# A change to a kernel

A Trainium2 kernel in raw Bass. Each change is traced through the code before it is run; then its result is given, and at the end why.

## The inputs

From the reference program:

~~~python
D_MODEL = 1024
BATCH = 1
SEQ = 512
DEPTH = 2
N_HEADS = 16
HEAD_DIM = D_MODEL // N_HEADS
D_FF = -(-8 * D_MODEL // (3 * 256)) * 256
N_A_LAYERS = DEPTH // 2
N_B_LAYERS = DEPTH - N_A_LAYERS
BLOCK = 128
ROPE_THETA = 10000.0
NORM_EPS = 1e-6
DILATED_BRANCHES = ((128, 1), (512, 4), (2048, 16))
DEPTH_2 = 1
CHUNK = 64
D_SHORT = D_MODEL
D_CONF = D_MODEL
SHORT_K = 3
CONF_K = 31
D_FF_2 = -(-8 * D_MODEL // (3 * 256)) * 256
N_MOD = 6
EPS = 1e-6
LN_EPS = 1e-5
SPLITS = (D_SHORT, 2 * D_SHORT, 3 * D_SHORT,
          3 * D_SHORT + D_CONF, 3 * D_SHORT + 2 * D_CONF,
          3 * D_SHORT + 2 * D_CONF + D_MODEL)
D_IN = 3 * D_SHORT + 2 * D_CONF + 2 * D_MODEL
_drawn_inputs = setup_inputs
def setup_inputs(seed=0):
    out = dict(first_inputs(seed))
    for name, value in second_inputs(seed + 1).items():
        if name != "x":
            out[name + "_2"] = value
    return out
def setup_inputs(seed=0):
    import zlib
    import numpy as np
    out = dict(_drawn_inputs(seed))
    spreads = {}
    factors = {'norm_mix': 3.285,
     'norm_kv': 8.0,
     'norm_ffn': 2.92,
     'norm_final': 2.728,
     'norm_mix_g_2': 3.016,
     'conv_conf_b_2': 27.103,
     'conf_ln_g_2': 51.937,
     'conf_ln_b_2': 183.037,
     'norm_ffn_g_2': 3.701}
    for name, (base, spread) in spreads.items():
        noise = np.random.default_rng([zlib.crc32(name.encode()), seed]).standard_normal(out[name].shape)
        drawn = base * np.exp(spread * noise) if base else spread * noise
        out[name] = __import__('jax').numpy.asarray(drawn.astype(out[name].dtype))
    for name, factor in factors.items():
        out[name] = (out[name] * factor).astype(out[name].dtype)
    return out
~~~

## The kernel

This version passes the check below. Parts that the changes do not touch are left out, as marked.

~~~python
from contextlib import ExitStack
import numpy as np
import concourse.bass as bass
from concourse import mybir
F32 = mybir.dt.float32
F32R = mybir.dt.float32r
BF16 = mybir.dt.bfloat16
ALU = mybir.AluOpType
ACT = mybir.ActivationFunctionType
P = 128
SEQ = 512
D = 1024
KD = D // P
# ... lines 14 to 21 left out
EPS = 1e-6
# ... lines 23 to 28 left out
U_FFN = (16, 66, 140)
U_CONF, U_SHORT, U_GA, U_GB, U_CO, U_OUT = 100, 108, 120, 128, 132, 136
ADA_TILES = PARTS[0] + KD + PARTS[1]
ROWS = 4
# ... lines 33 to 78 left out
def loop(eng, lo, hi, body, peel=False):
    if peel:
        body(lo)
        lo += 1
    with eng.Fori(lo, hi) as i:
        body(i)
def build_program(nc, x_t, const_d, vec_d, stream, ada_w, c_row, out_t):
    with ExitStack() as ctx:
        def sb(name, shape, dt=F32, stack=ctx):
            return stack.enter_context(nc.sbuf_tensor(name, shape, dt))
        def sem(name):
            return ctx.enter_context(nc.semaphore(name))
        h = sb("h", [P, KD, SEQ])
        xh, xl = sb("xh", [P, KD, SEQ], F32R), sb("xl", [P, KD, SEQ], F32R)
        yh, yl = sb("yh", [P, KD, SEQ], F32R), sb("yl", [P, KD, SEQ], F32R)
# ... lines 94 to 99 left out
        rstd = sb("rstd", [P, SEQ])
        ssum = sb("ssum", [P, SEQ])
# ... lines 102 to 133 left out
        csb, sgt = sb("csb", [P, SEQ]), sb("sgt", [P, SEQ])
# ... lines 135 to 137 left out
        O = ctx.enter_context(nc.psum_tensor("O", [P, SEQ], F32))
# ... lines 139 to 147 left out
        sq_ready, sq_added = sem("sq_ready"), sem("sq_added")
# ... lines 149 to 152 left out
        rstd_ready = sem("rstd_ready")
        wide, wide_rstd, wide_ln = sem("wide"), sem("wide_rstd"), sem("wide_ln")
# ... lines 155 to 161 left out
        x_hi, x_lo = sem("x_hi"), sem("x_lo")
# ... lines 163 to 176 left out
        ada_land = [sem(f"ada_land{s}") for s in range(ROWS)]
# ... lines 178 to 192 left out
            return ap.bitcast(F32)
        def tile(buf, n):
            return buf[:, n, :] if isinstance(n, int) else buf[:, bass.ds(n, 1), :].rearrange("p a s -> p (a s)")
        def col(buf, n):
            return buf[:, n:n + 1] if isinstance(n, int) else buf[:, bass.ds(n, 1)]
        ident = con[:, C_ID:C_ID + P]
# ... lines 199 to 207 stand in the diff
        FIRST = (U_CONF, U_FFN[2])
        POOL_OUT = 3
        LAST_FILL = ({0: 0, 2: 1, 10: 8, 13: 10, 15: 11, 24: 14}, {0: 0, 4: 3, 12: 8, 15: 10, 17: 11, 24: 14})
        WF = Z[3]
        FIRST_V = Z[3]
        first_sq = [sp[:, c, :] for c in range(BANKS)] + [ez[:, c, :] for c in range(KD - BANKS)]
        @block.sync
        def _(eng):
            def load(u, s):
                wait(eng, w_lo, 2 * (u - 1) + s + 1)
                g = 2 * u + s
                src = stream[g] if isinstance(g, int) else stream[bass.ds(g, 1)].rearrange("a p k c -> (a p) k c")
# ... lines 220 to 227 left out
            def load_ada(j, s):
                wait(eng, ada_sum, j - ROWS + 1)
                src = ada_w[j] if isinstance(j, int) else ada_w[bass.ds(j, 1)].rearrange("a p c -> (a p) c")
                eng.dma_start(araw[s][:, :], src).then_inc(ada_land[s], 16)
            at = 1
            for which in range(2):
                u, j = U_FFN[which], ADA_TILES * which
                with eng.Fori(at, u) as v:
                    load(v, 0)
                    load(v, 1)
                if which == 0:
                    eng.dma_start(cs[:, :], c_row).then_inc(in_c, 16)
                def beside_up(w):
                    for s in range(ROWS):
                        load(ROWS * w + u + s, 0)
                        load(ROWS * w + u + s, 1)
                        load_ada(ROWS * w + j + s, s)
                loop(eng, 0, PARTS[0] // ROWS, beside_up, peel=which == 0)
                u, j = u + PARTS[0], j + PARTS[0]
                with eng.Fori(0, KD // ROWS) as w:
                    for s in range(ROWS):
                        load(ROWS // 2 * w + u + s // 2, s % 2)
                        load_ada(ROWS * w + j + s, s)
# ... lines 251 to 276 left out
        def _(eng):
            def split_hi(u, s, behind=1):
                if isinstance(u, int) and u >= U_END:
                    return
                wait(eng, landed[s], 16 * (u + 1 - firsts[0]))
                wait(eng, used, 2 * (u - behind) + s + 1)
                eng.activation(wh[s][:, :, :], raw[s][:, :, :], ACT.Copy).then_inc(w_hi, 1)
# ... lines 284 to 287 left out
            def square(n, s, count, src, ready, value):
                wait_apart(eng, ready, value, passed)
                if not isinstance(count, int) or count > 1:
                    wait_apart(eng, sq_added, count - 1, passed)
# ... lines 292 to 314 left out
            def half_square(u, joint, rnd, s, half, second=False):
# ... lines 316 to 324 left out
                eng.wait_ge(sq_added, KD * rnd + n - 1)
# ... lines 326 to 330 left out
            def inverse_root(idx, rdx, total, out, eps, between, cols=slice(0, SEQ)):
                eng.wait_ge(wide, idx + 1)
                eng.activation(between[:, cols], total[:, cols], ACT.Ln, bias=epsc[:, eps:eps + 1],
                               scale=1.0 / D).then_inc(wide_ln, 1)
                eng.wait_ge(wide_ln, rdx + 1)
                eng.activation(out[:, cols], between[:, cols], ACT.Exp, scale=-0.5).then_inc(wide_rstd, 1)
            def attention(layer):
                base = PAIRS * layer
                def slot(i, par, gemm=True, attn=True):
# ... lines 340 to 371 left out
                    def values():
                        eng.wait_ge(v_tr, gp)
                        eng.activation(vn[:, :, :].rearrange("p b d -> p (b d)"), O[:, :], ACT.Copy).then_inc(v_nat, 1)
                    def out_hi():
                        wait_apart(eng, pv_done, gp, passed)
                        eng.activation(tile(yh, a), O[:, :], ACT.Copy).then_inc(o_hi, 1)
# ... lines 378 to 419 left out
                with eng.Fori(0, PAIRS // 2 - 1) as i:
# ... lines 421 to 427 left out
            def ffn(which, hid, last):
                u, f = U_FFN[which], FT * which
                for part, nt in enumerate(PARTS):
                    def unit(n, split=True):
                        v = n + u
                        if split:
                            split_hi(v + 1, 0)
                        if which < 2:
                            eng.wait_ge(evac[0], v + 1)
                            eng.activation(si[:, :], gs[:, :], ACT.Silu).then_inc(silu, 1)
                            split_hi(v + 1, 1)
                            wait_apart(eng, a_raw, n + f + 1, passed)
                            eng.activation(tile(hid, n), af[:, :], ACT.Copy).then_inc(a_hi, 1)
                        else:
                            eng.wait_ge(used, 2 * v + 1)
                            eng.wait_ge(evac[1], v)
                            eng.activation(sgt[:, :], G[0][:, :], ACT.Silu).then_inc(evac[0], 1)
                            if split:
                                split_hi(v + 1, 1)
                            wait_apart(eng, evac[1], v + 1, passed)
                            eng.activation(tile(hid, n), csb[:, :], ACT.Copy).then_inc(a_hi, 1)
                    j = ADA_TILES * which + (PARTS[0] + KD) * part
                    if which == 2 and part == 0:
                        unit(0, False)
# ... lines 452 to 461 stand in the diff
                    u, f, j = u + nt, f + nt, j + nt
                    if part < len(PARTS) - 1:
                        with eng.Fori(0, KD // ROWS) as w:
                            for s in range(ROWS):
                                split_hi(ROWS // 2 * w + u + s // 2 + 1, s % 2)
                                if which < 2 and part == 0:
                                    sum_ada(ROWS * w + j + s, s)
                    else:
                        last(u)
                    u += KD // 2
# ... lines 472 to 484 left out
            eng.preload_act_table_set("natural_log_exp_and_others")
            split_hi(0, 0)
            eng.wait_ge(in_vec, 16)
            for n in range(KD):
                if n == 4:
                    split_hi(0, 1)
                eng.wait_ge(in_h[n], 16)
                eng.activation(xh[:, n, :], h[:, n, :], ACT.Copy,
                               scale=vec[:, V_MIX0 + n:V_MIX0 + n + 1]).then_inc(x_hi, 1)
# ... lines 494 to 506 stand in the diff
                residual(u, Q_FIN, fin=True, pairs=KD // 2 - 1)
            ffn(1, yh, last_of_first)
            for s in range(2):
                split_first(U_CONF, s)
            firsts[0] += 1
            for s in range(2):
# ... lines 513 to 517 left out
            inverse_root(W_MIXA, R_MIXA, O, rstd, 1, csb, HALVES[0])
            modulated(0, 0, M_SH1, xh, pairs=(0,))
            half_square(U_CONF - 1, J_MIX, Q_FIN, 1, 1, second=True)
            half_square(U_CONF - 1, J_MIX, Q_FIN, 1, 1)
            modulated(0, 0, M_SH1, xh, pairs=(1, 2, 3))
            inverse_root(W_MIXB, R_MIXB, O, rstd, 1, csb, HALVES[1])
            modulated(0, 1, M_SH1, xh)
            eng.wait_ge(w_hi, 2 * (U_CONF + 1) + 1)
            split_hi(U_CONF + 1, 1, behind=2)
            inverse_root(W_FINB, R_FIN, Z[4], WF, 0, csb)
# ... lines 528 to 532 left out
            with eng.Fori(U_CONF + 1, U_CONF + KD) as u:
                split_hi(u + 1, 0)
                gate_conf(u)
                split_hi(u + 1, 1)
            with eng.Fori(0, KD // 2) as i:
                for par in range(2):
# ... lines 539 to 542 left out
                    split_hi(u + 1, s)
# ... lines 544 to 546 left out
                    eng.activation(csb[:, :], G[s][:, :], ACT.Copy).then_inc(evac[s], 1)
                    for j in (1, 2):
                        u, s = step(j)
                        split_hi(u + 1, s)
                    wait_apart(eng, evac[s], u + 1, passed)
                    eng.activation(tile(yh, 2 * i + par), sq[0][:, :], ACT.Copy).then_inc(s_hi, 1)
# ... lines 553 to 568 left out
            def ln_hi(n):
# ... lines 570 to 573 left out
                eng.activation(yh[:, n, :], acc[:, n, :], ACT.Copy).then_inc(u_hi, 1)
# ... lines 575 to 593 left out
            with eng.Fori(U_CO, U_CO + KD // 2) as u:
                for s in range(2):
# ... lines 596 to 598 left out
                    eng.activation(tile(xh, n), tmp[s][:, :], ACT.Copy).then_inc(mix_hi, 1)
# ... lines 600 to 613 left out
            eng.wait_ge(w_hi, 2 * (U_FFN[2] + 1) + 1)
# ... lines 615 to 626 left out
        def _(eng):
            def split_lo(u, s):
                if isinstance(u, int) and u >= U_END:
                    return
                eng.wait_ge(w_hi, 2 * u + s + 1)
                eng.tensor_tensor(wl[s][:, :, :], raw[s][:, :, :], f32(wh[s][:, :, :]), ALU.subtract).then_inc(w_lo, 1)
# ... lines 633 to 652 left out
            def operand_lo(hi, lo, n, gain, hi_sem, lo_sem, count):
                eng.wait_ge(hi_sem, count + 1)
# ... lines 655 to 674 left out
            def statistic(idx, eps, between=None):
                r = idx - (idx > S_MEAN)
                eng.wait_ge(stat, idx + 1)
                eng.tensor_scalar(var4[:, :], O[:, 0:NB], 1.0 / D, eps, ALU.mult, ALU.add).then_inc(var_ready, 1)
                eng.wait_ge(root_ready, r + 1)
                eng.tensor_tensor(tmp[0][:, :].rearrange("p (b t) -> p b t", b=NB),
                                  ident.unsqueeze(1).to_broadcast([P, NB, P]),
                                  root4[:, :].unsqueeze(2).to_broadcast([P, NB, P]), ALU.mult).then_inc(diag_ready, 1)
                if between is not None:
                    split_lo(*between)
                eng.wait_ge(spread, r + 1)
                eng.tensor_copy(rstd[:, :], O[:, :]).then_inc(rstd_ready, 1)
            def attention(layer):
                base = PAIRS * layer
                def slot(i, par, gemm=True, attn=True):
# ... lines 690 to 697 left out
                    def project(j, split=True):
# ... lines 699 to 713 left out
                        else:
                            bank = FIRST_V if layer == 0 and not attn and j == 2 else G[s]
                            eng.tensor_tensor(qkv[j][:, :], bank[:, :], rstd[:, :], ALU.mult).then_inc(evac[s], 1)
                        if split:
                            split_step(j)
                    def leave_a(c):
                        eng.wait_ge(stay_ready, BANKS * a + c + 1)
                        for o, w in ((0, 384), (384, 128)) if c < 2 else ((0, 256), (256, 256)) if c == 2 else ((0, SEQ),):
                            part = stay[:, c, o:o + w][:, ::-1]
# ... lines 723 to 755 left out
                    def out_lo():
                        eng.wait_ge(o_hi, gp)
                        eng.tensor_tensor(tile(yl, a), O[:, :], f32(tile(yh, a)), ALU.subtract).then_inc(o_lo, 1)
                    if layer == 0:
# ... lines 760 to 770 left out
                        if not attn:
                            split_step(0)
                            eng.wait_ge(wide_rstd, W_IN + 1)
# ... lines 774 to 805 left out
                with eng.Fori(0, PAIRS // 2 - 1) as i:
# ... lines 807 to 809 left out
                slot(PAIRS // 2, 0, gemm=False)
            def ffn(which, last):
                u, f = U_FFN[which], FT * which
                for part, nt in enumerate(PARTS):
                    def hidden(v, split=True):
                        n = v - u
                        if which < 2:
# ... lines 817 to 824 stand in the diff
                            split_lo(v + 1, 1)
                        else:
                            if split:
                                split_lo(v + 1, 0)
                            eng.wait_ge(used, 2 * v + 2)
                            eng.wait_ge(evac[0], v + 1)
                            eng.wait_ge(a_lo, n + f)
                            eng.tensor_tensor(csb[:, :], G[1][:, :], sgt[:, :], ALU.mult).then_inc(evac[1], 1)
                            split_lo(v + 1, 1)
                    if which == 2 and part == 0:
                        hidden(u, False)
                        loop(eng, u + 1, u + nt, hidden)
                    else:
                        loop(eng, u, u + nt, hidden, peel=which < 2 and part == 0)
                    u, f = u + nt, f + nt
                    if part < len(PARTS) - 1:
                        residual(u, gate=M_G2 if which == 2 else None)
                    else:
                        last(u)
                    u += KD // 2
            def modulated(rnd, half, gm, shift, hi, lo, between=None):
                r, cols = KD // 2 * (2 * rnd + half), HALVES[half]
                def scaled(bank, n):
                    eng.scalar_tensor_tensor(bank[:, cols], h[:, n, cols], gmc[:, gm + n:gm + n + 1], rstd[:, cols],
# ... lines 849 to 854 left out
                for i in range(KD // 2):
# ... lines 856 to 861 left out
                    if i == 0 and between is not None:
                        half_residual(*between)
                even_lo(KD // 2 - 1)
            def joint(u, j, rnd, root, gate, gm, shift, hi, lo):
# ... lines 866 to 870 left out
                for half in range(2):
                    eng.wait_ge(wide_rstd, root + half + 1)
                    modulated(rnd, half, gm, shift, hi, lo, between=None if half else (u, j, 1, 1, gate))
                    if half == 0:
                        split_lo(u + 2, 0)
            chain = Z
            def taps(t, part, parts):
                for k in range(-(-CONF_K * part // parts), -(-CONF_K * (part + 1) // parts)):
# ... lines 879 to 888 left out
            def conv_end(t):
# ... lines 890 to 893 left out
                eng.tensor_tensor(ssum[:, :], ssum[:, :], tile(acc, t), ALU.add).then_inc(tap_d, 1)
            split_lo(0, 0)
            for n in range(KD):
                if n == 6:
                    split_lo(0, 1)
                operand_lo(xh, xl, n, vec[:, V_MIX0 + n:V_MIX0 + n + 1], x_hi, x_lo, n)
            for n in range(1, KD):
                eng.wait_ge(sq_ready, n + 1)
                if n > 1:
                    eng.wait_ge(sq_added, n - 1)
                eng.tensor_tensor(ssum[:, :], first_sq[0] if n == 1 else ssum[:, :], first_sq[n],
                                  ALU.add).then_inc(sq_added, 2 if n == KD - 1 else 1)
            eng.wait_ge(in_con, 16)
            for dst, c in ((idb, C_ID), (maskb, C_MASK)):
# ... lines 908 to 915 stand in the diff
            eng.wait_ge(ada_sum, half)
            eng.tensor_tensor(modc[:, 0:half], adac[:, 0:half], vec[:, V_ADA:V_ADA + half], ALU.add).then_inc(modc_ready, 1)
# ... lines 918 to 931 stand in the diff
                                  ALU.add).then_inc(modc_ready, 1)
                eng.wait_ge(modc_ready, 2)
                for at, scale, gain in ((0, M_SC1, V_MIX2), (KD, M_SC2, V_FFN2)):
                    eng.scalar_tensor_tensor(gmc[:, at:at + KD], modc[:, scale:scale + KD], 1.0, vec[:, gain:gain + KD],
                                             ALU.add, ALU.mult).then_inc(gmc_ready, 1)
                eng.wait_ge(gmc_ready, 1)
                eng.tensor_tensor(gmc[:, 0:KD], gmc[:, 0:KD], vec[:, V_FIN:V_FIN + KD], ALU.mult).then_inc(gmc_ready, 1)
                residual(u, pairs=KD // 2 - 1)
            ffn(1, last_of_first)
# ... lines 941 to 944 left out
            joint(U_CONF - 1, J_MIX, 0, R_MIXA, None, 0, M_SH1, xh, xl)
            eng.wait_ge(wide_rstd, R_FIN + 1)
# ... lines 947 to 958 left out
            loop(eng, 0, 2, conf, peel=True)
            eng.wait_ge(evac[1], U_CONF + KD)
            def short(i):
                t = i + 2
                for par in range(2):
# ... lines 964 to 974 left out
                    eng.tensor_tensor(cv[:, PADS:], G[s][:, :], csb[:, :], ALU.mult).then_inc(evac[s], 1)
# ... lines 976 to 993 left out
                    eng.tensor_tensor(tile(yl, n), sq[0][:, :], f32(tile(yh, n)), ALU.subtract).then_inc(s_lo, 1)
                conv_end(t)
            loop(eng, 0, KD // 2, short, peel=True)
# ... lines 997 to 1011 left out
            def add_deviation(n):
                eng.wait_ge(sq_ready, KD * Q_VAR + n + 1)
                if n == 1:
                    eng.tensor_tensor(Z[0][:, :], sq[0][:, :], sq[1][:, :], ALU.add).then_inc(sq_added, 2)
                else:
                    eng.wait_ge(sq_added, KD * Q_VAR + n)
                    eng.tensor_tensor((Z[0] if n < KD - 1 else ssum)[:, :], Z[0][:, :], sq[n % 2][:, :],
                                      ALU.add).then_inc(sq_added, 1)
            eng.wait_ge(stat, S_MEAN + 1)
            eng.tensor_scalar(tmp[0][:, :], O[:, :], 1.0 / D, None, ALU.mult).then_inc(var_ready, 1)
            eng.wait_ge(var_ready, S_MEAN + 1)
            for n in range(3):
                centre(n)
            gate_a(KD - 1)
            for n in range(3, KD):
                centre(n)
                if n < KD - 1:
                    add_deviation(n - 2)
# ... lines 1030 to 1036 stand in the diff
                eng.tensor_tensor(yl[:, n, :], acc[:, n, :], f32(yh[:, n, :]), ALU.subtract).then_inc(u_lo, 1)
            ahead = 2
            for n in range(KD + ahead):
                if n < KD:
                    eng.tensor_tensor(acc[:, n, :], acc[:, n, :], rstd[:, :], ALU.mult).then_inc(ln_t, 1)
                if n >= ahead:
                    ln_lo(n - ahead)
# ... lines 1044 to 1047 left out
            def mix(u):
                for s in range(2):
# ... lines 1050 to 1054 left out
                    split_lo(u + 1, s)
# ... lines 1056 to 1058 left out
                    eng.tensor_tensor(tile(xl, n), tmp[s][:, :], f32(tile(xh, n)), ALU.subtract).then_inc(mix_lo, 1)
            loop(eng, U_CO, U_CO + KD // 2, mix, peel=True)
            eng.wait_ge(y_ready, KD)
            residual(U_OUT, gate=M_G1, pairs=KD // 2 - 1)
            joint(U_FFN[2] - 1, J_FFN, 1, R_FFNA, M_G1, KD, M_SH2, yh, yl)
            ffn(2, lambda u: residual(u, gate=M_G2, pairs=KD // 2 - 1))
# ... lines 1065 to 1067 left out
            for half, cols in enumerate(HALVES):
                eng.wait_ge(wide_rstd, R_OUTA + half + 1)
# ... lines 1070 to 1075 left out
        def _(eng):
            def clear(count):
                eng.memset(ssum[:, :], 0.0).then_inc(ss_clear, 1)
                eng.wait_ge(ss_clear, count + 1)
            def add_square(s, count):
                eng.wait_ge(sq_ready, count + 1)
                wait(eng, sq_added, count)
                eng.tensor_tensor(ssum[:, :], ssum[:, :], sq[s][:, :], ALU.add).then_inc(sq_added, 1)
# ... lines 1084 to 1093 left out
            def split_hi(u):
                eng.wait_ge(landed[0], 16 * (u - FIRST.index(u - 1)))
                eng.wait_ge(used, 2 * (u - 2) + 1)
                eng.wait_ge(w_hi, 2 * u)
                eng.tensor_copy(wh[0][:, :, :], raw[0][:, :, :]).then_inc(w_hi, 1)
            def add_half(joint, rnd, half, second=False):
# ... lines 1100 to 1105 left out
                eng.wait_ge(sq_added, KD * rnd + KD - 2)
                eng.tensor_tensor(ssum[:, cols], ssum[:, cols], sq[0][:, cols], ALU.add).then_inc(half_added, 1)
            def clear_after(idx, added):
                eng.wait_ge(wide, idx + 1)
                eng.wait_ge(half_added, added)
                eng.memset(ssum[:, :], 0.0).then_inc(sq_added, 2)
# ... lines 1112 to 1119 left out
            def inverse_root(idx, cleared):
                eng.wait_ge(var_ready, idx + 1)
                eng.tensor_tensor(root4[:, :], var4[:, :], mhalf[:, 0:1].to_broadcast([P, NB]), ALU.pow)\
                   .then_inc(root_ready, 1)
                clear(cleared)
# ... lines 1125 to 1157 left out
            def times_ada(j, s):
                eng.wait_ge(ada_land[s], 16 // ROWS * (j + ROWS - s))
                eng.tensor_tensor(araw[s][:, :], araw[s][:, :], cs[:, :], ALU.mult).then_inc(ada_times, 1)
            def ffn(which, hid_h, hid_l, rnd):
                f = FT * which
                def hidden(m, part):
                    n = m - f
                    if which < 2:
                        u = U_FFN[which] + sum(PARTS[:part]) + part * (KD // 2)
                        eng.wait_ge(silu, m + 1)
                        eng.wait_ge(evac[1], u + n + 1)
                        wait(eng, a_lo, m)
                        eng.tensor_tensor(af[:, :], si[:, :], us[:, :], ALU.mult).then_inc(a_raw, 1)
                        eng.wait_ge(a_hi, m + 1)
                        eng.tensor_tensor(tile(hid_l, n), af[:, :], f32(tile(hid_h, n)), ALU.subtract)\
                           .then_inc(a_lo, 1)
                    else:
                        eng.wait_ge(a_hi, m + 1)
                        eng.tensor_tensor(tile(hid_l, n), csb[:, :], f32(tile(hid_h, n)), ALU.subtract)\
                           .then_inc(a_lo, 1)
                for part, nt in enumerate(PARTS):
                    j = ADA_TILES * which + (PARTS[0] + KD) * part
                    if which < 2 and part < 2:
                        def with_ada(w):
                            for s in range(ROWS):
                                times_ada(ROWS * w + j + s, s)
                                hidden(ROWS * w + f + s, part)
                        loop(eng, 0, nt // ROWS, with_ada, peel=f == 0)
                    else:
                        loop(eng, f, f + nt, lambda m: hidden(m, part), peel=f == 0)
                    f += nt
                    if which < 2 and part == 0:
                        with eng.Fori(0, KD // ROWS) as w:
                            for s in range(ROWS):
                                times_ada(ROWS * w + (j + nt) + s, s)
                add_round(rnd, second=which == 1, but_last=which > 0)
            def split_lo(u, s):
                eng.wait_ge(w_hi, 2 * u + s + 1)
                eng.wait_ge(w_lo, 2 * u + s)
                eng.tensor_tensor(wl[s][:, :, :], raw[s][:, :, :], f32(wh[s][:, :, :]), ALU.subtract).then_inc(w_lo, 1)
            eng.memset(mhalf[:, :], -0.5).then_inc(ss_clear, 1)
            eng.memset(phalf[:, :], 0.5).then_inc(gfe_sum, 1)
            eng.memset(epsc[:, 0:1], EPS).then_inc(gfe_sum, 1)
            eng.memset(epsc[:, 1:2], EPS * EPS).then_inc(gfe_sum, 1)
            eng.wait_ge(wide, W_IN + 1)
# ... lines 1203 to 1216 stand in the diff
            add_half(J_MIX, Q_FIN, 0, second=True)
            split_hi(U_CONF + 1)
            add_half(J_MIX, Q_FIN, 1, second=True)
            modulated(0, xh, xl)
            clear_after(W_FINB, 2 * J_MIX + 2)
            eng.memset(cin[:, :, 0:PADC], 0.0).then_inc(padded, 1)
            eng.memset(cv[:, 0:PADS], 0.0).then_inc(padded, 1)
            split_lo(U_CONF + 1, 1)
            with eng.Fori(U_CONF + 2, U_GB + 1) as u:
                for s in range(2):
                    split_lo(u, s)
            split_lo(U_GB + 1, 0)
            inverse_root(S_VAR, 5)
            split_lo(U_GB + 1, 1)
            for u in (U_GB + 2, U_GB + 3, U_CO):
                for s in range(2):
                    split_lo(u, s)
            add_round(Q_FFN2, but_last=True)
            add_half(J_FFN, Q_FFN2, 0)
            split_hi(U_FFN[2] + 1)
            add_half(J_FFN, Q_FFN2, 1)
            modulated(1, yh, yl)
            clear_after(W_FFNB, 2 * J_FFN + 2)
            ffn(2, xh, xl, Q_OUT)
            add_half(J_OUT, Q_OUT, 0)
            add_half(J_OUT, Q_OUT, 1)
            for half, cols in enumerate(HALVES):
                for n in range(POOL_OUT):
                    eng.wait_ge(hg_ready, n + 1)
                    eng.wait_ge(wide_rstd, R_OUTA + half + 1)
                    eng.tensor_tensor(h[:, n, cols], acc[:, n, cols], tmp[0][:, cols], ALU.mult).then_inc(done_p, 1)
        @block.tensor
        def _(eng):
            def product(u, s, src_h, src_l, ready, before, kt=KD, ks=None, bank=None, half=None, at=None, first=False,
                        done=used):
                cols = slice(0, SEQ) if half is None else HALVES[half]
                total = (G[s] if bank is None else bank)[:, cols if at is None else HALVES[at]]
                hi, lo = (fwh[s], fwl[s]) if first else (wh[s], wl[s])
                for k in (range(kt) if ks is None else ks):
                    if k == 0:
                        eng.wait_ge(w_lo, 2 * u + s + 1)
                        if bank is None:
                            wait(eng, evac[s], u)
                    if ready is mod_lo:
                        eng.wait_ge(ready[k % 2], before // 2 + k // 2 + 1)
                    else:
                        eng.wait_ge(ready, before + k + 1)
                    eng.matmul(total, hi[:, k, :], src_h[:, k, cols], start=k == 0, stop=False)
                    eng.matmul(total, hi[:, k, :], src_l[:, k, cols], start=False, stop=False)
                    mm = eng.matmul(total, lo[:, k, :], src_h[:, k, cols], start=False, stop=k == kt - 1)
                    if k == kt - 1 and done is not None:
                        mm.then_inc(done, 1)
            def steps(u0, pairs, src_h, src_l, ready, before, kt=KD):
# ... lines 1270 to 1279 stand in the diff
                    mm = eng.matmul(O[:, at + b:at + b + 1], total[:, BLK * b:BLK * b + BLK], ones[:, 0:1], start=True, stop=True)
                mm.then_inc(stat, 1)
            def wide_half(out, half, added, count, total, last, ready, value):
                cols = HALVES[half]
                eng.wait_ge(added, count)
                eng.matmul(out[:, cols], ones, total[:, cols], start=True, stop=False)
                eng.wait_ge(ready, value)
                eng.matmul(out[:, cols], ones, last[:, cols], start=False, stop=True).then_inc(wide, 1)
            def wide_square(out, half, joint, rnd):
                ready = (sq_ready, KD * (rnd + 1)) if half else (half_sq, 3 * joint + 2)
                wide_half(out, half, half_added, 2 * joint + half + 1, ssum, sq[1], *ready)
            def wide_second(out, half):
                wide_half(out, half, sq2_added, KD + half + 1, ssum2, tmp[1], sq2_ready, KD + 2 * half)
            def joint(u, src_h, src_l, ready, before, kt, first_sum):
                for s in range(2):
                    product(u, s, src_h, src_l, ready, before, kt, half=0, done=half_used)
                product(u, 0, src_h, src_l, ready, before, kt, bank=LATE[0], half=1, at=0)
                first_sum()
                product(u, 1, src_h, src_l, ready, before, kt, bank=LATE[1], half=1, at=0)
            def first_unit(u, src_h, src_l, before, sums):
                for half in range(2):
                    for k in range(KD):
                        for s in range(2):
                            product(u, s, src_h, src_l, mod_lo, before + KD * half, ks=[k], half=half, first=True,
# ... lines 1304 to 1306 left out
            def spread_root(idx):
                eng.wait_ge(diag_ready, idx - (idx > S_MEAN) + 1)
                eng.matmul(O[:, :], ones, tmp[0][:, :], start=True, stop=True).then_inc(spread, 1)
            def attention(layer):
                base = PAIRS * layer
                x_before = 2 * KD * layer
                def slot(i, par, gemm=True, attn=True):
# ... lines 1314 to 1318 left out
                    def project(lo, hi):
                        if not gemm:
                            for m in range(LAST_FILL[layer][lo], LAST_FILL[layer][hi]):
                                product(U_WO[layer], m // 7, yh, yl, o_lo, base, ks=[m % 7])
                            return
                        for j in range(3):
                            ks = range(max(lo - 8 * j, 0), min(hi - 8 * j, 8))
# ... lines 1326 to 1388 left out
                    def values():
                        u, s = step(-1)
                        eng.wait_ge(evac[s], u + 1)
                        for b in range(NB):
                            mm = eng.transpose(O[:, BLK * b:BLK * b + BLK], qkv[2][:, BLK * b:BLK * b + BLK], ident)
# ... lines 1394 to 1405 left out
                    elif layer == 0:
                        project(0, 13)
                        eng.wait_ge(in_con, 16)
                        eng.wait_ge(sq_added, KD)
                        eng.matmul(O[:, :], ones, ssum[:, :], start=True, stop=True).then_inc(wide, 1)
                        project(13, 16)
                        product(1, 0, xh, xl, x_lo, 0, bank=FIRST_V)
                        eng.wait_ge(consts, 2)
                        eng.wait_ge(evac[0], 2)
                    elif attn:
# ... lines 1416 to 1425 left out
                    else:
                        project(0, 8)
                        statistic(sq_added, KD * (Q_MID + 1))
                        project(8, 10)
                        spread_root(S_MID)
                        project(10, 24)
                slot(0, 0, attn=False)
                with eng.Fori(0, PAIRS // 2 - 1) as i:
                    slot(i, 1)
# ... lines 1435 to 1458 stand in the diff
                    u, f = u + KD // 2, f + nt
            def output(layer):
                for s in range(2):
                    product(U_WO[layer], s, yh, yl, o_lo, PAIRS * layer, ks=[KD - 1])
# ... lines 1463 to 1472 stand in the diff
            first_unit(U_CONF, xh, xl, 0, {2: lambda: wide_second(O, 1), 5: lambda: wide_square(Z[4], 1, J_MIX, Q_FIN)})
            steps(U_CONF + 1, 7 + 12, xh, xl, mod_lo, KD)
            with eng.Fori(U_GA, U_GA + KD - 1) as u:
                product(u, 0, xh, xl, mod_lo, KD)
                product(u, 1, yh, yl, s_lo, 0)
            u = U_GA + KD - 1
            product(u, 0, xh, xl, mod_lo, KD)
            product(u, 1, yh, yl, s_lo, 0, ks=range(0, 2))
            eng.wait_ge(tap_d, NV_OPS * KD)
            eng.matmul(O[:, :], ones, ssum[:, :], start=True, stop=True).then_inc(stat, 1)
            product(u, 1, yh, yl, s_lo, 0, ks=range(2, KD))
            product(U_GB, 0, xh, xl, mod_lo, KD)
            product(U_GB, 1, xh, xl, mod_lo, KD)
            statistic(sq_added, KD * (Q_VAR + 1))
            u = U_GB + 1
            product(u, 0, xh, xl, mod_lo, KD, ks=range(0, 5))
            spread_root(S_VAR)
            product(u, 0, xh, xl, mod_lo, KD, ks=range(5, KD))
            product(u, 1, xh, xl, mod_lo, KD)
            steps(u + 1, 2, xh, xl, mod_lo, KD)
            steps(U_CO, 4, yh, yl, u_lo, 0)
            steps(U_OUT, 3, xh, xl, mix_lo, 0)
            joint(U_FFN[2] - 1, xh, xl, mix_lo, 0, KD, lambda: wide_square(O, 0, J_FFN, Q_FFN2))
            first_unit(U_FFN[2], yh, yl, 2 * KD, {3: lambda: wide_square(O, 1, J_FFN, Q_FFN2)})
            ffn(2, yh, yl, xh, xl, 3 * KD, ready=mod_lo)
            joint(U_END - 1, xh, xl, a_lo, 3 * FT - PARTS[2], PARTS[2], lambda: wide_square(O, 0, J_OUT, Q_OUT))
            eng.wait_ge(wide_ln, R_OUTA + 1)
            wide_square(O, 1, J_OUT, Q_OUT)
# ... lines 1501 to 1503 left out
def ffn_tiles(gate, up, down):
    g, u, at = tiles(gate), tiles(up), 0
    out = []
    for nt in PARTS:
        out.append(np.stack([g[at:at + nt], u[at:at + nt]], 1).reshape(2 * nt, P, KD, P))
        d = np.zeros((KD, P, KD, P), down.dtype)
        d[:, :, 0:nt] = tiles(down[at * P:(at + nt) * P])
        out.append(d)
        at += nt
# ... lines 1513 to 1554 left out
~~~

## The check

Each version is built for the chip and then run in the instruction-level simulator with its race detector on. The run must end, and the outputs must be finite and agree with the reference within bounds. A version can fail by a data race, a semaphore race, a deadlock, NaN or inf, wrong values, a read of memory that it has not written, or a refusal by the build. The simulator fills memory that was never written with NaN and refuses most reads of bytes that still belong to an earlier tile.

## Change 1, to the kernel above

~~~diff
--- before.py
+++ after.py
@@ -199,9 +199,9 @@
         ones = con[:, C_ONE:C_ONE + P]
         ssum2 = con[:, C_COUNT:C_COUNT + SEQ]
         Q_IN, Q_FFN0, Q_MID, Q_FFN1, Q_FIN, Q_VAR, Q_FFN2, Q_OUT = range(8)
-        S_FFN0, S_MID, S_FFN1, S_MEAN, S_VAR = range(5)
-        W_IN, W_MIXA, W_FINA, W_MIXB, W_FINB, W_FFNA, W_FFNB, W_OUTA, W_OUTB = range(9)
-        R_IN, R_MIXA, R_MIXB, R_FIN, R_FFNA, R_FFNB, R_OUTA, R_OUTB = range(8)
+        S_MID, S_MEAN, S_VAR = range(3)
+        W_IN, W_FFN0, W_FFN1, W_MIXA, W_FINA, W_MIXB, W_FINB, W_FFNA, W_FFNB, W_OUTA, W_OUTB = range(11)
+        R_IN, R_FFN0, R_FFN1, R_MIXA, R_MIXB, R_FIN, R_FFNA, R_FFNB, R_OUTA, R_OUTB = range(10)
         J_MIX, J_FFN, J_OUT = range(3)
         HALVES = (slice(0, SEQ // 2), slice(SEQ // 2, SEQ))
         LATE = (Z[4], Z[3])
@@ -452,10 +452,11 @@
                         with eng.Fori(1, nt) as n:
                             unit(n)
                     elif which < 2 and part < 2:
-                        with eng.Fori(0, nt // ROWS) as w:
+                        def with_ada(w):
                             for s in range(ROWS):
-                                unit(ROWS * w + s)
+                                unit(ROWS * w + s, which > 0 or part > 0 or not isinstance(w, int) or s > 0)
                                 sum_ada(ROWS * w + j + s, s)
+                        loop(eng, 0, nt // ROWS, with_ada, peel=which == 0 and part == 0)
                     else:
                         with eng.Fori(0, nt) as n:
                             unit(n)
@@ -494,13 +495,17 @@
             for n in range(KD):
                 eng.activation(first_sq[n], h[:, n, :], ACT.Square).then_inc(sq_ready, 1)
             attention(0)
+            eng.preload_act_table_set("natural_log_exp_and_others")
             residual(U_WO[0], Q_FFN0, V_FFN0)
+            inverse_root(W_FFN0, R_FFN0, O, rstd, 0, csb)
+            split_hi(U_FFN[0] + 1, 0)
             eng.wait_ge(in_c, 16)
             eng.activation(cs[:, :], cs[:, :], ACT.Silu).then_inc(cs_ready, 1)
             ffn(0, yh, lambda u: residual(u, Q_MID, V_MIX1, V_KV))
             eng.preload_act_table_set("natural_log_exp_and_others")
             attention(1)
             residual(U_WO[1], Q_FFN1, V_FFN1)
+            inverse_root(W_FFN1, R_FFN1, O, rstd, 0, csb)
             def last_of_first(u):
                 eng.preload_act_table_set("natural_log_exp_and_others")
                 eng.wait_ge(gfe_ready, 1)
@@ -817,8 +822,7 @@
                             eng.wait_ge(used, 2 * v + 1)
                             wait(eng, silu, n + f)
                             eng.tensor_tensor(gs[:, :], G[0][:, :], rstd[:, :], ALU.mult).then_inc(evac[0], 1)
-                            if not (isinstance(v, int) and v == U_FFN[which]):
-                                split_lo(v + 1, 0)
+                            split_lo(v + 1, 0)
                             eng.wait_ge(used, 2 * v + 2)
                             wait(eng, a_raw, n + f)
                             eng.tensor_tensor(us[:, :], G[1][:, :], rstd[:, :], ALU.mult).then_inc(evac[1], 1)
@@ -908,8 +912,7 @@
                 eng.tensor_copy(dst[:, :], con[:, c:c + P]).then_inc(consts, 1)
             attention(0)
             residual(U_WO[0], x_before=KD, gains=V_FFN0)
-            statistic(S_FFN0, EPS, between=(U_FFN[0] + 1, 0))
-            eng.wait_ge(rstd_ready, 1)
+            eng.wait_ge(wide_rstd, R_FFN0 + 1)
             ffn(0, lambda u: residual(u, x_before=2 * KD, gains=V_MIX1, x2_before=0, gains2=V_KV))
             half = ADA_TILES
             eng.tensor_tensor(gfe[:, :], vec[:, V_FIN:V_FIN + KD], vec[:, V_FIN:V_FIN + KD], ALU.mult).then_inc(gfe_sum, 1)
@@ -918,14 +921,13 @@
             eng.wait_ge(gfe_sum, 4)
             eng.tensor_scalar(gfe[:, :], gfe[:, :], EPS, None, ALU.add).then_inc(gfe_sum, 1)
             statistic(S_MID, EPS)
-            eng.wait_ge(rstd_ready, 2)
+            eng.wait_ge(rstd_ready, S_MID + 1)
             for at in (C_COS, C_SIN):
                 eng.tensor_tensor(con[:, at:at + SEQ], con[:, at:at + SEQ], rstd[:, :], ALU.mult).then_inc(tables, 1)
             eng.wait_ge(tables, 2)
             attention(1)
             residual(U_WO[1], x_before=3 * KD, gains=V_FFN1)
-            statistic(S_FFN1, EPS, between=(U_FFN[1] + 1, 0))
-            eng.wait_ge(rstd_ready, 3)
+            eng.wait_ge(wide_rstd, R_FFN1 + 1)
             def last_of_first(u):
                 eng.wait_ge(ada_sum, 2 * half)
                 eng.tensor_tensor(modc[:, half:2 * half], adac[:, half:2 * half], vec[:, V_ADA + half:V_ADA + 2 * half],
@@ -1030,7 +1032,7 @@
             for n in range(KD - 3, KD):
                 add_deviation(n)
             statistic(S_VAR, LN_EPS)
-            eng.wait_ge(rstd_ready, 4)
+            eng.wait_ge(rstd_ready, S_VAR)
             eng.wait_ge(centred, KD)
             def ln_lo(n):
                 eng.wait_ge(u_hi, n + 1)
@@ -1203,14 +1205,16 @@
             clear(1)
             attention(0)
             add_round(Q_FFN0)
-            inverse_root(S_FFN0, 2)
+            eng.wait_ge(wide, W_FFN0 + 1)
+            clear(2)
             eng.wait_ge(cs_ready, 1)
             ffn(0, yh, yl, Q_MID)
             inverse_root(S_MID, 3)
             attention(1)
             add_round(Q_FFN1)
             eng.memset(ssum2, 0.0).then_inc(sq2_added, 2)
-            inverse_root(S_FFN1, 4)
+            eng.wait_ge(wide, W_FFN1 + 1)
+            clear(4)
             eng.wait_ge(gfe_sum, 5)
             eng.tensor_tensor(gfe[:, :], gfe[:, :], phalf[:, 0:1].to_broadcast([P, KD]), ALU.pow).then_inc(gfe_ready, 1)
             ffn(1, yh, yl, Q_FIN)
@@ -1270,10 +1274,6 @@
                 with eng.Fori(u0, u0 + pairs) as u:
                     for s in range(2):
                         product(u, s, src_h, src_l, ready, before, kt)
-            def both(u, src_h, src_l, ready, before):
-                for k in range(KD):
-                    for s in range(2):
-                        product(u, s, src_h, src_l, ready, before, ks=[k])
             def statistic(ready, count, total=ssum, at=0):
                 eng.wait_ge(ready, count)
                 for b in range(NB):
@@ -1435,24 +1435,18 @@
                     slot(i + 1, 0)
                 slot(PAIRS // 2 - 1, 1)
                 slot(PAIRS // 2, 0, gemm=False)
-            def ffn(which, src_h, src_l, hid_h, hid_l, x_before, stat_idx=None, count=None, ready=x_lo):
+            def ffn(which, src_h, src_l, hid_h, hid_l, x_before, count=None, ready=x_lo):
                 u, f = U_FFN[which], FT * which
                 for part, nt in enumerate(PARTS):
                     if part == 0 and which == 2:
                         steps(u + 1, nt - 1, src_h, src_l, ready, x_before)
-                    elif part == 0 and stat_idx is not None:
+                    elif part == 0:
                         product(u, 0, src_h, src_l, ready, x_before)
-                        statistic(sq_added, count)
-                        product(u, 1, src_h, src_l, ready, x_before, ks=range(0, 7))
-                        spread_root(stat_idx)
-                        product(u, 1, src_h, src_l, ready, x_before, ks=range(7, KD))
-                        steps(u + 1, 1, src_h, src_l, ready, x_before)
-                    elif part == 0:
-                        both(u, src_h, src_l, ready, x_before)
+                        eng.wait_ge(sq_added, count)
+                        eng.matmul(O[:, :], ones, ssum[:, :], start=True, stop=True).then_inc(wide, 1)
+                        product(u, 1, src_h, src_l, ready, x_before)
                         steps(u + 1, nt - 1, src_h, src_l, ready, x_before)
-                    if which < 2 and part == 0:
-                        steps(u + 2, nt - 2, src_h, src_l, ready, x_before)
-                    elif part > 0:
+                    else:
                         steps(u, nt, src_h, src_l, ready, x_before)
                     u += nt
                     steps(u, KD // 2 - (which > 0 and part == 2), hid_h, hid_l, a_lo, f, nt)
@@ -1463,10 +1457,10 @@
                 steps(U_WO[layer] + 1, 3, yh, yl, o_lo, PAIRS * layer)
             attention(0)
             output(0)
-            ffn(0, xh, xl, yh, yl, KD, S_FFN0, KD * (Q_FFN0 + 1))
+            ffn(0, xh, xl, yh, yl, KD, KD * (Q_FFN0 + 1))
             attention(1)
             output(1)
-            ffn(1, xh, xl, yh, yl, 3 * KD, S_FFN1, KD * (Q_FFN1 + 1))
+            ffn(1, xh, xl, yh, yl, 3 * KD, KD * (Q_FFN1 + 1))
             joint(U_CONF - 1, yh, yl, a_lo, 2 * FT - PARTS[2], PARTS[2], lambda: wide_second(O, 0))
             eng.wait_ge(half_evac, 2 * J_MIX + 1)
             wide_square(Z[4], 0, J_MIX, Q_FIN)
~~~

### Trace

1. Hunks in diff order.
 - Constants: S_* shrinks to S_MID=0, S_MEAN=1, S_VAR=2. W_FFN0=1 and W_FFN1=2 are inserted, as are R_FFN0=1 and R_FFN1=2, and later W_/R_ names shift by two.
 - ScalarE ffn: the ada loop gains a peeled first trip for layer 0, part 0, which skips one `split_hi`.
 - ScalarE main: a table preload, two `inverse_root(..., O, rstd, 0, csb)` calls and `split_hi(U_FFN[0] + 1, 0)`.
 - VectorE `hidden`: `split_lo(v + 1, 0)` becomes unconditional.
 - VectorE main: two `statistic` calls become waits on wide_rstd; the rstd_ready values change, S_VAR's included.
 - GpSimd: two `inverse_root` calls become a wait on wide plus `clear`.
 - TensorE: `both` is removed, and ffn part 0 gets a full-width matmul of ssum into O. The calls lose the statistic index.

2. Count of `wide`. TensorE increments in order: attention(0) gives 1, ffn(0) gives 2, ffn(1) gives 3, then `wide_second(O, 0)` gives 4. The waits are W_IN+1=1, W_FFN0+1=2, W_FFN1+1=3, W_MIXA+1=4. Each index matches its increment.

3. Count of wide_ln and wide_rstd on ScalarE. Attention(0)'s root is in lines left out, but VectorE waits there for `W_IN + 1` = 1. FFN0 raises both to 2, FFN1 to 3, and `R_MIXA` = 3 waits for 4. VectorE waits 2 before ffn(0) and 3 before ffn(1), which agree.

4. Remaining statistics.
 - stat: S_MID gives 1, the mean matmul gives 2, S_VAR gives 3. `eng.wait_ge(stat, idx + 1)` asks 1 and 3, and `eng.wait_ge(stat, S_MEAN + 1)` asks 2.
 - var_ready: S_MID 1, the mean's tensor_scalar 2, S_VAR 3. GpSimd asks 1 and 3, and the VectorE mean wait asks S_MEAN+1=2.
 - root_ready, diag_ready and spread: r is 0 for S_MID and 2-1=1 for S_VAR, so the waits are 1 and 2, with two increments each.
 - rstd_ready: increments 1 and 2; the waits are S_MID+1=1 and S_VAR=2. The missing +1 on the second is right, because the mean has no spread.

5. ss_clear. The mhalf memset makes 1, `clear(1)` makes 2, `clear(2)` makes 3, `inverse_root(S_MID, 3)` makes 4, `clear(4)` makes 5 and `inverse_root(S_VAR, 5)` makes 6. Each clear waits count+1, so replacing the two roots by direct clears keeps the sequence.

6. Can GpSimd zero ssum while TensorE reads it? The wait is `eng.wait_ge(wide, W_FFN0 + 1)`, and the increment hangs on the matmul that reads `ssum[:, :]`. The Trainium skill's PSUM page says an increment attached to the matmul fires at its completion, so the clear comes after the read. FFN1 is the same with 3.

7. Is ssum complete when read? TensorE waits sq_added for KD*(0+1+1)=16 in ffn(0) and KD*(3+1)=32 in ffn(1), the values the old statistic used. The operands `ones` and `ssum` and the full-bank O output have the form of attention(0)'s `eng.matmul(O[:, :], ones, ssum[:, :], ...)`. 512 fp32 columns fill one 2 KiB bank, which is legal. Each entry of O is the column sum over partitions, repeated on all partitions, which is what `scale=1.0 / D` in Ln expects. Exp(-0.5*Ln(ss/D+eps)) is the old (ss/D+EPS)^-0.5. Column 0 of epsc is EPS.

8. Who wrote epsc before ScalarE reads it as bias? GpSimd memsets it before its first `wait_ge(wide, W_IN + 1)`, then its round of adds feeds sq_added 16, TensorE waits on that and ScalarE waits on wide. The chain covers both new calls.

9. Bank O. The last readers before it are attention's `out_hi` on ScalarE and `out_lo` on VectorE. TensorE's output(0) waits `o_lo` for the last pair before reaching ffn, so the new matmul follows both. While ScalarE reads O for Ln, TensorE may run product(16,1), into `G[s]` = G[1], a different bank. The next printed write of O after ffn(0) is attention(1)'s statistic, which waits sq_added for Q_MID=24. Those squares come from ScalarE after the Ln. After ffn(1) it is `wide_second(O, 0)`, waiting on squares issued later on ScalarE. No collision appears.

10. csb and rstd. Ln writes csb; Exp waits `wide_ln` before reading it, which covers the same-engine read-after-write. No printed line uses csb before FFN0's Ln; attention(0)'s root is in lines left out, and VectorE's wait for it precedes the x_lo and sq_added chain. The next user is another Ln on ScalarE, for FFN1 or MIXA, which waits on wide behind signals that VectorE sends after its own wait on wide_rstd. Old readers of rstd are all on VectorE, the evacuations in attention among them, in program order before the residual whose x_lo gates TensorE's product(u,0) and hence wide. New readers wait wide_rstd. S_MID's tensor_copy into rstd follows the wait on 2 and the wait on spread, whose matmul waited diag_ready, raised by VectorE behind its reads of ffn(0). The write-after-read is ordered.

11. Weight pipeline, FFN0, u=16. TensorE runs product(16,0), making used 33, then wide, then product(16,1), making used 34, then steps(17, nt-1). ScalarE after the root calls `split_hi(17, 0)`, waiting used 2*16+0+1=33, and makes w_hi 35. VectorE `hidden(16)` waits used 33, writes gs (evac[0] 17), then `split_lo(17, 0)` waits w_hi 35, already met independently of VectorE. Next us is produced, and `split_lo(17, 1)` needs w_hi 36, from ScalarE's `split_hi(v + 1, 1)` inside unit(0), after evac[0] 17 and silu. No cycle.

12. Is slot 0 split exactly once for unit 17? The peeled trip has w=0 as an int. For s=0 the expression is `which > 0 or part > 0 or not isinstance(w, int) or s > 0` = False, so it is skipped. s=1 gives unit(1), which splits 18, as it should. Later trips have a loop register for w, so the expression is True. Part 1 uses peel=False and splits. The trips 0, then 1..3 of PARTS[0]//4, cover the same tiles; LIFO or index drift is absent, since `loop` raises lo by one.

13. FFN1, u=66. `which > 0` keeps every split: `split_hi(67, 0)` waits used 133, from product(66,0). VectorE's peeled `hidden(66)` formerly skipped `split_lo(67, 0)` because the statistic's `between` did it. The statistic is gone and the call now always runs, once. w_lo order stays 135, 136. The last trip's v+1 belongs to the down projection, as it did.

14. Deadlock between the root and the loads? ScalarE waits wide 2; TensorE needs product(16,0), with w_lo 33 and x_lo from VectorE's residual, plus sq_added from GpSimd, fed by ScalarE squares issued before the root. VectorE waits wide_rstd only after its residual. product(16,1) needs w_lo 34. Its ScalarE half falls in residual's body, left out and untouched. `load(17, 0)` waits w_lo 33, and `load_ada(0, 0)` has a non-positive wait. cs_ready now comes after the root, and GpSimd waits for it only after clear(2). All progress.

15. TensorE loop coverage. Part 0 of layers 0 and 1: unit u, then nt-1 more, totalling nt, against the old 1+1+(nt-2). Layer 2 part 0 keeps nt-1 after first_unit. Other parts use `steps(u, nt, ...)`. The ffn(2) call passes `ready=mod_lo` by keyword, so the dropped parameter is harmless. The printed text has no further use of `both`.

16. Tables: Ln and Exp share natural_log_exp, named by the skill's ScalarE page, and Silu comes after. The peeled `sum_ada` gets an int; its body is left out and cannot be checked, though `col` and `tile` accept ints and unit(0, False) already ran with an int.

17. No fault was found. The riskiest new access is ScalarE's Exp into rstd in place of VectorE's copy, closed by `eng.wait_ge(wide_rstd, R_FFN0 + 1)` for readers and by the residual, x_lo, wide chain for earlier readers. The remaining doubt lies in left-out lines that might hold old literals. The forecast is a pass.

Verdict before the run: it passes the check (chance of passing: 88 in 100).

### Result

The version deadlocked.

~~~text
DeadlockException: Deadlock detected!
simulate(): machine quiescent with 32 timeline(s) still parked — deadlock:
  core 0 I-12512: parked on SemWait { wait: SyncWait { sync_type: semaphore, id: 113, ant_name: Some("w_lo"), wait_mode: sem_ge_reg, wait_value: None, wait_reg: Some("SP_tmp_394") }, receive_overhead_ns: 0 }
  core 0 I-1817: parked on SemWait { wait: SyncWait { sync_type: semaphore, id: 114, ant_name: Some("used"), wait_mode: sem_ge_imm, wait_value: Some(101), wait_reg: None }, receive_overhead_ns: 8 }
  core 0 I-4303: parked on SemWait { wait: SyncWait { sync_type: semaphore, id: 112, ant_name: Some("w_hi"), wait_mode: sem_ge_reg, wait_value: None, wait_reg: Some("DVE_tmp_4300") }, receive_overhead_ns: 7 }
  core 0 I-7108: parked on SemWait { wait: SyncWait { sync_type: semaphore, id: 125, ant_name: Some("var_ready"), wait_mode: sem_ge_imm, wait_value: Some(1), wait_reg: None }, receive_overhead_ns: 35 }
  core 0 I-9280: parked on SemWait { wait: SyncWait { sync_type: semaphore, id: 148, ant_name: Some("x_lo"), wait_mode: sem_ge_imm, wait_value: Some(24), wait_reg: None }, receive_overhead_ns: 29 }
[cut]
~~~

## Trying a fix

`used` >= 101 is what `split_hi(51, 0)` asks, and `x_lo` >= 24 is k = 7 of attention(1)'s first product, for which `w_lo` 101 has already passed. `var_ready` >= 1 is GpSimd at S_MID. VectorE is therefore most likely in ffn(0)'s last residual, waiting for `w_hi` 102, although ScalarE is already past unit 50: one high split is missing. The printed counts leave only the new skip. `PARTS[0]` is likely 8, so after the peel `loop` opens `Fori(1, 2)`. A one-trip loop likely hands its body a plain int, so `isinstance(w, int)` also skips `split_hi(21, 0)` in `unit(4)`. Later splits satisfy the waits one late, until the next one, `split_hi(51, 0)`, is itself parked on `used` 101. The skip must hold only for w = 0 and s = 0; testing the value keeps the early split. No other printed new line uses this test.

~~~diff
--- before.py
+++ after.py
@@ -455,5 +455,5 @@
                         def with_ada(w):
                             for s in range(ROWS):
-                                unit(ROWS * w + s, which > 0 or part > 0 or not isinstance(w, int) or s > 0)
+                                unit(ROWS * w + s, which > 0 or part > 0 or not isinstance(w, int) or w + s > 0)
                                 sum_ada(ROWS * w + j + s, s)
                         loop(eng, 0, nt // ROWS, with_ada, peel=which == 0 and part == 0)
~~~

With the value tested, only unit(0) omits its split, and `split_hi(U_FFN[0] + 1, 0)` supplies it, so `w_hi` reaches 102 and VectorE can finish the residual. No semaphore or buffer is added. The weak point is that the int from a one-trip loop is inferred from the missing count, not printed. Phases after ffn(0), with the new root of FFN1 and the shifted indices, have not run yet; their printed counts agree. Chance of passing: 85 in 100.

The patched version passed the check.

The pass confirms that the skip left one split out, and it bears out the plain int that the try could only infer. It says nothing of which engine waited where in the left-out residual, which the try guessed. The patch cures the fault and gives up nothing of the change; it was not run on a chip.

## Why change 1 failed

`PARTS[0]` is certain, not likely. `D_FF` is 2816, or 22 tiles; with three parts of at most `KD`, the first two whole multiples of `ROWS`, the parts are 8, 8 and 6. Both trips of the peeled loop then see an int, and a guard on the type cannot tell them apart. Before the change, `Fori(0, nt // ROWS)` called `unit(ROWS * w + s)` with no guard. The Trainium skill's page on debugging hangs names unsatisfiable waits as a cause, so a chip would likely hang too.

The trace in hindsight. Step 12 went wrong. It wrote "The trips 0, then 1..3 of PARTS[0]//4" and "Later trips have a loop register for w". The first is a miscount: with 8 tiles in part 0, trip 1 alone follows the peel. The second assumed that `Fori` always yields a register, without asking about a range of one trip. Counting `w_hi` over w=1 with an int would have shown 101 where `split_lo(50, 1)` asks for 102.

Step 14's "All progress" traced the first unit and not the second group of `ROWS`, and step 17's "No fault was found" fell with it. The counts of steps 2 to 5 for the roots, `wide` and the clears held in the patched version.

To carry over. When a peeled loop body picks out its first trip by `isinstance(w, int)`, count the trips that remain. If one remains its index may also be an int, so check that the guard tests the value, and recount the semaphore over that trip.
